# A change to a kernel

A Trainium2 kernel in raw Bass. Each change is traced through the code before it is run; then its result is given, and at the end why.

## The inputs

From the reference program:

~~~python
D_MODEL = 1024
BATCH = 1
SEQ = 128
DEPTH = 2
DEC_BATCH = 1
DEC_SEQ = 256
PAST_LEN = 128
GRID_W = 64
N_EVEN = (DEPTH + 1) // 2
N_ODD = DEPTH // 2
LRU_WIDTH = D_MODEL // 2
LRU_HEADS = 8
LRU_BLOCK = LRU_WIDTH // LRU_HEADS
LRU_C = 8.0
LRU_CONV = 4
SC_WIDTH = D_MODEL // 2
SC_CONV = 3
IN_WIDTH = 2 * LRU_WIDTH + 3 * SC_WIDTH
N_HEADS = 16
HEAD_DIM = D_MODEL // N_HEADS
WIN_R = 8
WIN_C = 16
Q_BLOCK = 128
D_FF = 2816
N_EXPERTS = 8
TOP_K = 2
EPS = 1e-6
NEG_INF = -1e30
kernel_name = "hybrid_diffusion_rglru_shortconv_natten_moe_step"
~~~

The reference program's inputs, by name, type and shape:

~~~text
x_prompt: float32 [1, 128, 1024]
x_sample: float32 [1, 256, 1024]
state_lru: float32 [1, 1, 2, 512]
cache_k: float32 [1, 1, 16, 128, 64]
cache_v: float32 [1, 1, 16, 128, 64]
c: float32 [1, 1024]
c_ctx: float32 [1024]
norm1_g: float32 [2, 1024]
norm2_g: float32 [2, 1024]
w_mod: float32 [2, 1024, 6144]
b_mod: float32 [2, 6144]
w_in: float32 [1, 1024, 2560]
lru_conv_w: float32 [1, 4, 512]
lru_conv_b: float32 [1, 512]
lru_wa: float32 [1, 2, 8, 64, 64]
lru_ba: float32 [1, 2, 512]
lru_wx: float32 [1, 2, 8, 64, 64]
lru_bx: float32 [1, 2, 512]
lru_lam: float32 [1, 2, 512]
sc_conv_w: float32 [1, 3, 512]
sc_conv_b: float32 [1, 512]
w_out: float32 [1, 1024, 1024]
ffn_w_gate: float32 [1, 1024, 2816]
ffn_w_up: float32 [1, 1024, 2816]
ffn_w_down: float32 [1, 2816, 1024]
w_qkv: float32 [1, 1024, 3072]
w_o: float32 [1, 1024, 1024]
rpb: float32 [1, 16, 15, 31]
w_router: float32 [1, 1024, 8]
moe_w_gate: float32 [1, 8, 1024, 2816]
moe_w_up: float32 [1, 8, 1024, 2816]
moe_w_down: float32 [1, 8, 2816, 1024]
final_g: float32 [1024]
~~~

## The kernel

This version passes the check below. Parts that the changes do not touch are left out, as marked.

~~~python
from contextlib import ExitStack
import numpy as np
import concourse.bass as bass
from concourse import mybir
F32 = mybir.dt.float32
F32R = mybir.dt.float32r
I32 = mybir.dt.int32
U32 = mybir.dt.uint32
ALU = mybir.AluOpType
ACT = mybir.ActivationFunctionType
AX_X = mybir.AxisListType.X
P = 128
D = 1024
KC = D // P
T_PROMPT, T_SAMPLE = 128, 256
TILES = (T_PROMPT + T_SAMPLE) // P
GRID_W = 64
HEADS, HD = 16, 64
WIN_C, RPB_R, RPB_C = 16, 15, 31
LRU_W = 512
LC = LRU_W // P
# ... lines 22 to 26 left out
STEPS = len(WIDTH)
PIECES = 4
# ... lines 29 to 31 left out
GAP = 2
W = T_PROMPT + GAP + T_SAMPLE
S0 = T_PROMPT + GAP
TOK = [0, S0, S0 + P]
SLOT = 6144
SLOTS = 3
UNIT = 2048
# ... lines 39 to 41 left out
    at = 0
# ... lines 43 to 52 left out
SHIFT_SCALE = 2 * KC
# ... lines 54 to 74 left out
def hybrid_step(nc, consts, x_prompt, x_sample, state_lru, cache_k, cache_v, c, c_ctx, norm1_g, norm2_g,
# ... lines 76 to 80 left out
    with ctx:
        def sb(name, shape, dt=F32):
            return ctx.enter_context(nc.sbuf_tensor(name, shape, dt))
        def sem(name):
            return ctx.enter_context(nc.semaphore(name))
# ... lines 86 to 89 left out
        mod_extra = sb("mod_extra", [P, UNIT])
        k_sb = sb("k_sb", [P, N_CONST])
        vec_rows = sb("vec_rows", [P, 2, P])
# ... lines 93 to 98 left out
        stats = sb("stats", [P, 8, 4])
# ... lines 100 to 102 left out
        with ExitStack() as first:
            work = first.enter_context(nc.sbuf_tensor("work", [P, WORK], F32))
            xn = first.enter_context(nc.sbuf_tensor("xn", [P, KC * W], F32))
            hn_t = first.enter_context(nc.sbuf_tensor("hn_t", [P, KC, W], F32))
# ... lines 107 to 111 left out
        def at(off, *dims):
            n = int(np.prod(dims))
            v = work[:, off:off + n]
            if len(dims) == 2:
                v = v.rearrange("p (a b) -> p a b", a=dims[0])
            if len(dims) == 3:
                v = v.rearrange("p (a b c) -> p a b c", a=dims[0], b=dims[1])
            return v
        ident = k_sb[:, C_ID:C_ID + P]
        before = k_sb[:, C_BEFORE:C_BEFORE + P]
        ones = k_sb[:, C_ONES:C_ONES + P]
        xn_tok = xn[:, 0:TILES * D].rearrange("p (t d) -> p t d", t=TILES)
# ... lines 124 to 143 left out
        mod_bias = at(SPLIT + GROUP, GROUP)[0:2, :]
        st_rows = at(SPLIT + 2 * GROUP, P)
# ... lines 146 to 158 stand in the diff
        sums = at(o + 3 * D, TILES, HEADS)
        mx = at(o + 3 * D + 48, 2, 1)
        nmx = at(o + 3 * D + 50, 2, 1)
        assert o + 3 * D + 52 <= WORK
# ... lines 163 to 193 left out
        ps = ctx.enter_context(nc.psum_tensor("ps", [P, 8, 512], F32))
        s_const, s_x, s_vec, s_bd, s_cache, s_bias, s_router = (sem("ld_" + n) for n in
# ... lines 196 to 205 left out
        vec_t, cols_ok, cond_ok = sem("vec_turned"), sem("cols_ok"), sem("cond_ok")
        mod_ok = sem("mod_ok")
# ... lines 208 to 214 stand in the diff
        gap_ok, bdz = sem("gap_ok"), sem("bd_zeroed")
        pj = sem("proj_done")
# ... lines 217 to 222 left out
        out_ps, res_ok = sem("mix_product"), sem("residual_ok")
# ... lines 224 to 228 left out
        ffn_done = sem("ffn_done")
        qk_ps, qk_ok, v_ps, v_ok = sem("qk_ps"), sem("qk_ok"), sem("v_ps"), sem("v_ok")
# ... lines 231 to 239 stand in the diff
        idx_ok, gathered, xg_turned, xgt_d, xgt_a = (
            [sem(n + k) for k in "ab"] for n in ("idx_ok", "gathered", "xg_turned", "xg_t_dve_", "xg_t_act_"))
        done, y_d, y_a, y_st = ([sem(n + k) for k in "ab"] for n in ("expert_done_", "y_dve_", "y_act_", "y_stored_"))
        collected = sem("collected")
# ... lines 244 to 250 stand in the diff
        F_IN, F_OUT, F_FFN = 0, 5, 7
# ... lines 252 to 282 left out
        def down_raw(s, j):
            return ring[:, s, 4096:4096 + WIDTH[j] // P * D].rearrange("p (f d) -> p f d", d=D)
        def split_piece(j, s, part, n):
            k = slice(n * KC // PIECES, (n + 1) * KC // PIECES)
# ... lines 287 to 289 left out
            return slice(START[j], START[j] + WIDTH[j])
# ... lines 291 to 297 stand in the diff
                items.append((kind, m, eng))
        ev_n = []
        nd = na = 0
        for kind, m, eng in items:
# ... lines 302 to 304 left out
        for n, (kind, m, eng) in enumerate(items):
            first_item.setdefault(kind, n)
        PB = 6
        units = [(t, h) for t in (1, 2, 0) for h in range(HEADS)]
        def reverse(v):
            return v.rearrange("p (t q) -> p t q", t=2)[:, :, ::-1]
        def by_tile(v):
            return v.rearrange("p (t q) -> p t q", t=2)
        block = ctx.enter_context(nc.Block())
        @block.sync
        def _(sp):
            def fill(n, dst, src):
                if n >= SLOTS:
                    sp.wait_ge(*last_use(n - SLOTS))
                sp.dma_start(dst, src).then_inc(ring_full[slot_of(n)], 16)
            def mod_group(src, g, first):
                for s in range(4):
                    if not first:
                        sp.wait_ge(mod_used, g * 4 + (s - 3))
                    sp.dma_start(mod_slot(s).rearrange("p (k f) -> p k f", k=KC),
# ... lines 325 to 336 stand in the diff
            for f in range(2):
# ... lines 338 to 340 left out
            for j in range(STEPS):
# ... lines 342 to 344 left out
                sp.dma_start(gate_up_raw(s, j)[:, 1], wu[:, :, cols_of(j)]).then_inc(ring_full[s], 16)
                if j == 0:
                    sp.wait_ge(mod_used, 48)
                if j >= SLOTS:
                    sp.wait_ge(down_used, j - SLOTS + 1)
                sp.dma_start(down_raw(s, j), wd[:, START[j] // P:(START[j] + WIDTH[j]) // P]).then_inc(down_full[s], 16)
            wq = w_qkv[0].rearrange(kview, p=P)
            for f in range(6):
                g = QKV_ORDER[f]
                fill(F_QKV + f, slab(F_QKV + f), wq[:, :, g * 512:(g + 1) * 512])
                if f == SLOTS - 1:
                    sp.wait_ge(out_ps, 2 * TILES)
                    sp.wait_ge(lo_ok, PIECES * STEPS)
                    for h in range(HEADS):
                        for rl in range(2):
                            first = (h * RPB_R + 4 + rl) * RPB_C + (WIN_C - 1) - (GRID_W - 1)
                            src = bass.AP(rpb.tensor, first, [[1, GRID_W], [RPB_C, 6], [1, GRID_W]])
# ... lines 362 to 416 left out
        def _(pool):
            n_chain = [0]
            def ordered(ins):
                n_chain[0] += 1
                ins.then_inc(chain_p, 1)
                pool.wait_ge(chain_p, n_chain[0])
# ... lines 423 to 488 left out
        def _(act):
            n_chain = [0]
            def ordered(ins):
                n_chain[0] += 1
                ins.then_inc(chain_a, 1)
                act.wait_ge(chain_a, n_chain[0])
# ... lines 495 to 509 left out
            for dst, src in rows:
                act.dma_start(dst, src).then_inc(s_vec, 16)
            act.dma_start(x[:, 0, :], x_prompt[0]).then_inc(s_x, 16)
            act.dma_start(x[:, 1:3, :], x_sample[0].rearrange("(t p) d -> p t d", p=P)).then_inc(s_x, 16)
            act.wait_ge(bdz, 1)
            for d in range(2):
                for g, wt in enumerate((lru_wa, lru_wx)):
                    for b in range(2):
                        dst = bd[64 * b:64 * b + 64, (2 * d + g) * LC:(2 * d + g + 1) * LC, 64 * b:64 * b + 64]
                        src = wt[0, d].rearrange("(c b) i j -> b i c j", b=2)[b]
                        act.dma_start(dst, src).then_inc(s_bd, 16)
# ... lines 521 to 524 left out
            def mod_out(*groups):
                for g in groups:
                    if g:
                        act.wait_ge(mod_stored, 16 * g)
                    for hf in range(2):
                        act.wait_ge(mod_used, 4 * g + 2 * hf + 2)
# ... lines 531 to 542 stand in the diff
                    squares(n)
                act.wait_ge(var_ok, n + 1)
# ... lines 545 to 550 stand in the diff
                    if ci % 2:
                        act.wait_ge(nt_done, n * KC + ci + 1)
                        for g, (lo, hi, plo) in enumerate(((0, T_PROMPT, 0), (S0, W, P))):
                            ins = act.activation(hn_t[:, ci, lo:hi], ps[:, ci, plo:plo + hi - lo], ACT.Identity,
                                                 bias=modv[:, base + ci, g:g + 1], scale=gains[:, ci, g:g + 1])
                        ins.then_inc(hn_act, 1)
            def gate_in(n):
                at_ = (n // 2) * MODS + (3 * (n % 2) + 2) * D
                if n:
                    act.wait_ge(res_ok, n * TILES)
                else:
                    act.wait_ge(mod_stored, 16 * (2 * MODS // GROUP))
                for g in range(2):
# ... lines 564 to 574 stand in the diff
                if m == 0 and kind in mods_before:
                    mod_out(*mods_before[kind])
                act.wait_ge(pj, n + 1)
                src = ps[:, n % PB, 0:W]
                if kind == "c":
                    act.wait_ge(gap_ok, 3)
                    ins = act.activation(cvpad[:, m, 2:2 + W], src, ACT.Copy)
# ... lines 582 to 591 left out
                if kind == "gate" and m == 15:
                    act.wait_ge(lam_ok, 1)
                    for d in range(2):
                        if d:
                            act.wait_ge(mix_ok, 1)
                        act.wait_ge(ev_a, [v for (s, v), it in zip(ev_n, items) if it[:2] == ("gate", 15)][0])
                        for ch in range(LC):
                            act.activation(dec[:, ch, :], gr[d][:, ch, :], ACT.Exp,
                                           scale=lamk[:, d * LC + ch:d * LC + ch + 1])
                        for ch in range(LC):
                            ins = act.activation(gr[d][:, ch, :], gr[d][:, ch, :], ACT.Tanh,
                                                 scale=lamk[:, d * LC + ch:d * LC + ch + 1])
# ... lines 604 to 611 stand in the diff
            for dst in (*busy, y_rows[EXPERTS * TILES * P:, :]):
                dst = dst.rearrange("(p r) (q f) -> p (r q) f", p=P, f=256)
                act.dma_start(dst, zeros[:, :].unsqueeze(1).to_broadcast([P, dst.shape[1], 256])).then_inc(y_zero, 16)
            act.wait_ge(st_r, 1)
            act.dma_start(new_state[0, 0].rearrange("d (r p) -> (d r) p", p=P), st_rows[0:8, :]).then_inc(st_out, 16)
            def split_high(j, s):
                for n in range(PIECES):
                    raw, high = split_piece(j, s, 0, n)
                    act.activation(high, raw, ACT.Copy).then_inc(hi_ok, 1)
            def split_high_ffn(j):
                n = F_FFN + j
                act.wait_ge(ring_full[slot_of(n)], filled(n))
                split_high(j, slot_of(n))
# ... lines 625 to 631 stand in the diff
            act.wait_ge(hn_act, 2 * 4)
# ... lines 633 to 638 stand in the diff
                act.activation(buf[0][:, 0:WIDTH[j]], ps[:, 0, 0:WIDTH[j]], ACT.Silu).then_inc(silu_ok[k], 1)
            for j in range(STEPS):
                for k in range(TILES):
                    silu(k, j, j, ffn_buf)
                if j + 2 < STEPS:
                    split_high_ffn(j + 2)
            norm(2)
            gate_in(2)
            for n in range(16):
                if n % 2:
# ... lines 649 to 655 stand in the diff
                                       scale=HD ** -0.5).then_inc(qk_ok, 1)
            for n in range(6):
                if n % 2:
                    act.wait_ge(v_ps, n + 1)
                    f, t = n // 3, n % 3
                    act.activation(v_tok[:, t, f * 512:(f + 1) * 512], ps[:, n, :], ACT.Copy).then_inc(v_ok, 1)
            act.wait_ge(v_ok, 3)
            act.wait_ge(v_dve_ok, 3)
            act.dma_start(new_v[0, 0].rearrange("h s d -> s h d"),
                          v_tok[:, 0, :].rearrange("p (h d) -> p h d", h=HEADS)).then_inc(st_kv, 16)
            act.wait_ge(kt_ok, 1)
            act.dma_start(new_k[0, 0].rearrange("h s d -> s h d"),
# ... lines 668 to 697 stand in the diff
                    act.wait_ge(hk_ps, n + 1)
                    t, hf = n // 2, n % 2
                    act.activation(xn_tok[:, t, hf * 512:(hf + 1) * 512], ps[:, n, :], ACT.Copy).then_inc(hk_ok, 1)
                    act.wait_ge(hk_ok, t + 1)
                    act.wait_ge(hk_dve, t + 1)
                    act.dma_start(hn_rows[t * P:(t + 1) * P, :], xn_tok[:, t, :]).then_inc(hk_st, 16)
            act.wait_ge(st_kv, 32)
# ... lines 705 to 708 left out
            act.activation(dv, dv, ACT.Exp).then_inc(exp_v, 1)
# ... lines 710 to 714 left out
            def turned_in(k, count):
                act.wait_ge(xg_turned[k], count)
# ... lines 717 to 777 left out
        def _(dve):
            n_chain = [0]
            def ordered(ins):
                n_chain[0] += 1
                ins.then_inc(chain_d, 1)
                dve.wait_ge(chain_d, n_chain[0])
            def col(name, n):
                return cols[:, COL[name] + n:COL[name] + n + 1]
            def mod_columns(a, b, bank):
                dve.wait_ge(vec_t, 2 if a == 0 else 3)
                dve.tensor_copy(modv[:, a:b, :],
                                ps[:, bank, 0:2 * P].rearrange("p (g m) -> p m g", g=2)[:, 0:b - a, :]).then_inc(mod_ok, 1)
            def set_gains(n):
# ... lines 791 to 795 left out
                dve.scalar_tensor_tensor(out=gains[:, :, :], in0=modv[:, base:base + 8, :], scalar=1.0,
                                         in1=cols[:, g0:g0 + 8].unsqueeze(2).to_broadcast([P, 8, 2]),
                                         op0=ALU.add, op1=ALU.mult).then_inc(gains_ok, 1)
            def norm(n):
                if n < 4:
                    set_gains(n)
                dve.wait_ge(ssq_ok, TILES * (n + 1))
# ... lines 803 to 812 stand in the diff
                for ci in range(0, KC, 2):
                    dve.wait_ge(nt_done, n * KC + ci + 1)
                    for g, (lo, hi, plo) in enumerate(((0, T_PROMPT, 0), (S0, W, P))):
# ... lines 816 to 824 stand in the diff
                        b = ps[:, bank(t, hf), :]
                        dve.tensor_tensor(b, b, gate_b[:, min(t, 1), lo:hi], ALU.mult).then_inc(chain_d, 1)
                        n_chain[0] += 1
                    dve.wait_ge(chain_d, n_chain[0])
                    for hf in range(2):
                        lo, hi = hf * 512, hf * 512 + 512
                        ins = dve.tensor_tensor(x[:, t, lo:hi], x[:, t, lo:hi], ps[:, bank(t, hf), :], ALU.add)
                        if hf == 0:
                            n_chain[0] += 1
                            ins.then_inc(chain_d, 1)
                        else:
                            ins.then_inc(res_ok, 1)
            dve.wait_ge(vec_t, 1)
            dve.tensor_copy(cols[:, 0:N_COLS], ps[:, 0, 0:N_COLS]).then_inc(cols_ok, 1)
            dve.wait_ge(cols_ok, 1)
# ... lines 840 to 846 stand in the diff
            dve.wait_ge(lam_e, 2)
            ordered(dve.tensor_scalar(lamk, lamz, 2.0, None, ALU.add))
            ordered(dve.reciprocal(lamk, lamk))
# ... lines 850 to 860 left out
            for m in range(LC):
                n = first_item["x"] + m
                dve.wait_ge(pj, n + 1)
                dve.tensor_copy(xpad[:, m, 2:2 + W], ps[:, n % PB, 0:W]).then_inc(ev_d, 1)
# ... lines 865 to 921 left out
            def split_low(j, s, count, pieces):
                for n in pieces:
                    raw, high = split_piece(j, s, 0, n)
                    _, low = split_piece(j, s, 1, n)
                    dve.wait_ge(hi_ok, count + (n + 1))
# ... lines 927 to 934 stand in the diff
            norm(1)
            dve.wait_ge(nt_done, 2 * KC)
            for t in range(TILES):
                tok = slice(TOK[t], TOK[t] + P)
# ... lines 939 to 944 stand in the diff
                dve.tensor_tensor(buf[1][:, 0:w], buf[0][:, 0:w], ps[:, 0, w:2 * w], ALU.mult).then_inc(h_ok[k], 1)
            def hidden_turned(k, j, count, buf):
                w = WIDTH[j]
                dve.wait_ge(h_turned[k], count + 1)
                dve.tensor_copy(buf[2][:, 0:w // P, :], ps[:, 1, 0:w].rearrange("p (f t) -> p f t", t=P))\
                    .then_inc(ht_ok[k], 1)
            for j in range(STEPS):
                for k in range(TILES):
                    ahead = k == TILES - 1 and j + 2 < STEPS
                    hidden(k, j, j, ffn_buf)
                    if ahead:
                        split_low_ffn(j + 2, range(0, PIECES // 2))
# ... lines 957 to 969 stand in the diff
                                      ALU.mult).then_inc(qk_dve, 1)
            dve.wait_ge(kt_ps, 1)
            dve.tensor_copy(k_out, ps[:, 6:8, :].rearrange("p a b -> p (a b)")).then_inc(kt_ok, 1)
            for n in range(0, 6, 2):
                dve.wait_ge(v_ps, n + 1)
                f, t = n // 3, n % 3
# ... lines 976 to 981 stand in the diff
                dve.wait_ge(sc_ps, u + 1)
                if u >= 2:
                    dve.wait_ge(p_ok, u - 1)
                if t:
                    j0 = 6 * h + 2 - 2 * (t - 1)
                    dve.tensor_tensor(s_buf[:, u % 2, 0:256].rearrange("p (a b) -> p a b", a=4),
                                      ps[:, u % 2, 0:256].rearrange("p (a b) -> p a b", a=4),
                                      bias[:, j0:j0 + 4, :], ALU.add).then_inc(s_ok, 1)
                    dve.tensor_copy(s_buf[:, u % 2, 256:384], ps[:, u % 2, 256:384]).then_inc(s_ok, 1)
                else:
                    dve.sem_inc(s_ok, 1)
                    dve.tensor_copy(s_buf[:, u % 2, 0:P], ps[:, u % 2, 0:P]).then_inc(s_ok, 1)
# ... lines 994 to 1019 stand in the diff
                dve.wait_ge(hk_ps, n + 1)
                t, hf = n // 2, n % 2
                dve.tensor_copy(xn_tok[:, t, hf * 512:(hf + 1) * 512], ps[:, n, :]).then_inc(hk_dve, 1)
            dve.wait_ge(lg_ps, 1)
            dve.wait_ge(st_kv, 32)
# ... lines 1025 to 1124 left out
            for t in range(TILES):
# ... lines 1126 to 1130 left out
                dve.tensor_tensor(x[:, t, :], x[:, t, :], a, ALU.add).then_inc(res_ok, 1)
            dve.wait_ge(res_ok, 4 * TILES)
            norm(4)
            dve.wait_ge(s_fin, 16)
            for t in range(TILES):
                dve.scalar_tensor_tensor(out=xn_tok[:, t, :], in0=x[:, t, :], scalar=stats[:, 4, t:t + 1], in1=fin_b,
                                         op0=ALU.mult, op1=ALU.mult).then_inc(y_fin, 1)
        @block.tensor
        def _(pe):
# ... lines 1140 to 1150 stand in the diff
            def mod_groups(lo, hi):
                with pe.Fori(lo, hi) as g:
                    for s in range(4):
                        if s % 2 == 0:
                            pe.wait_ge(mod_copied, g * 2 + (s // 2 + 1))
                        pe.wait_ge(mod_full[s], g * 16 + 16)
                        wt = mod_slot(s).rearrange("p (k f) -> p k f", k=KC)
                        for k in range(KC):
# ... lines 1159 to 1168 stand in the diff
            pe.wait_ge(s_const, 16)
# ... lines 1170 to 1183 stand in the diff
                if kind == "gate":
                    if n == first_item["gate"]:
                        pe.wait_ge(s_bd, 16 * 8)
                    pe.wait_ge(xc_ok, m % 4 + 1)
                    pe.matmul(ps[:, n % PB, 0:W], bd[:, m, :], xc[:, m % 4, :], start=True, stop=True).then_inc(pj, 1)
                    continue
                f = fill_n[kind]
                if m == 0:
                    full(F_IN + f)
                for k in range(KC):
                    ins = pe.matmul(ps[:, n % PB, 0:W], slab(F_IN + f)[:, k, m * P:(m + 1) * P], hn_t[:, k, :],
# ... lines 1195 to 1201 stand in the diff
                    full(n)
                    for t in range(TILES):
                        for k in range(KC):
                            ins = pe.matmul(ps[:, bank(t, f), :], lhs[:, k, TOK[t]:TOK[t] + P], slab(n)[:, k, :],
                                            start=(k == 0), stop=(k == KC - 1))
                        if f == 1:
                            ins.then_inc(out_ps, 1)
# ... lines 1209 to 1215 stand in the diff
            turn(ps[0:8, 7, 0:P], st8).then_inc(st_t, 1)
            pe.wait_ge(y_ok, 1)
            product(0, F_OUT, y_t, lambda t, f: 3 * f + t)
            def gate_up(j, hi, lo, k):
                w = WIDTH[j]
                for c_ in range(KC):
                    for n, (xt, part) in enumerate(((hi, 0), (hi, 1), (lo, 0))):
# ... lines 1223 to 1225 left out
            def turn_hidden(k, j, count, buf):
                pe.wait_ge(h_ok[k], count + 1)
# ... lines 1228 to 1230 left out
            def down(s, j, k, count, buf):
                pe.wait_ge(ht_ok[k], count + 1)
# ... lines 1233 to 1290 left out
            for k in range(KC):
                ins = turn(ps[:, 6 + k // 4, (k % 4) * P:(k % 4 + 1) * P], kc_tok[:, k * P:(k + 1) * P])
            ins.then_inc(ctx_t, 1)
            pe.wait_ge(ctx_d, 1)
            pe.wait_ge(ctx_ok, 1)
            pe.wait_ge(v_dve_ok, 3)
# ... lines 1297 to 1303 stand in the diff
                    if u >= 2:
# ... lines 1305 to 1344 stand in the diff
            pe.wait_ge(s_router, 16)
            for t in range(TILES):
                for k in range(KC):
                    ins = pe.matmul(ps[:, 6, t * 8:(t + 1) * 8], hn_t[:, k, TOK[t]:TOK[t] + P], router[:, k, :],
                                    start=(k == 0), stop=(k == KC - 1))
            ins.then_inc(lg_ps, 1)
            for n in range(6):
                t, hf = n // 2, n % 2
# ... lines 1353 to 1444 left out
~~~

## The check

Each version is built for the chip and then run in the instruction-level simulator with its race detector on. The run must end, and the outputs must be finite and agree with the reference within bounds. A version can fail by a data race, a semaphore race, a deadlock, NaN or inf, wrong values, a read of memory that it has not written, or a refusal by the build. The simulator fills memory that was never written with NaN and refuses most reads of bytes that still belong to an earlier tile.

## Change 1, to the kernel above

~~~diff
--- before.py
+++ after.py
@@ -146,13 +146,13 @@
         bias = at(0, HEADS * 6, GRID_W)
         o = HEADS * 6 * GRID_W
         q_t = at(o, KC, W)
-        kk_t = at(o + KC * W, KC, W)
-        v_tok = at(o + 2 * KC * W, TILES, D)
+        kk_t = at(o + KC * W, KC, W + P)
+        kc_t = kk_t[:, :, W:W + P]
+        v_tok = at(o + 2 * KC * W + D, TILES, D)
         o += 2 * KC * W + TILES * D
-        kc_t = at(o, KC, P)
         vc = at(o + D, D)
         s_buf = mod_extra[:, 0:768].rearrange("p (a b) -> p a b", a=2)
-        p_buf = mod_extra[:, 768:1536].rearrange("p (a b) -> p a b", a=2)
+        p_buf = mod_extra[:, 768:1920].rearrange("p (a b) -> p a b", a=3)
         pt_buf = at(o + 2 * D, 2, 384)
         kc_tok = at(o + 2 * D, D)
         k_out = xn[:, 0:D]
@@ -208,7 +208,8 @@
         mod_copied, mod_bias_in, mod_row_ok, mod_stored, mod_in = (sem("mod_" + n) for n in
             ("copied", "bias_in", "row_ok", "stored", "rows_in"))
         gains_ok = sem("gains_ok")
-        ssq_ok, std_ok, xn_ok = sem("ssq_ok"), sem("std_ok"), sem("xn_ok")
+        ssq_ok, std_ok, rms_ok = sem("ssq_ok"), sem("std_ok"), sem("rms_ok")
+        xn_ok, xn_act = sem("xn_ok"), sem("xn_act_ok")
         var_ok = sem("var_ok")
         nt_done = sem("norm_turned")
         hn_dve, hn_act = sem("hn_dve"), sem("hn_act")
@@ -231,9 +232,9 @@
         kt_ps, kt_ok, ctx_t, ctx_ok = sem("kt_ps"), sem("kt_ok"), sem("ctx_turned"), sem("ctx_ok")
         st_kv = sem("st_kv")
         bias_ok = sem("bias_ok")
-        sc_ps, s_ok, max_ok, p_ok, pt_ps, pt_ok, pv = (sem(n) for n in
-            ("score_ps", "score_ok", "max_ok", "prob_ok", "prob_turned", "prob_t_ok", "pv_done"))
-        o_ok, ot_ps, ot_ok = sem("o_ok"), sem("o_turned"), sem("o_t_ok")
+        sc_ps, s_ok, max_ok, p_ok, pn_ok, pt_ps, pt_ok, pv = (sem(n) for n in
+            ("score_ps", "score_ok", "max_ok", "exp_ok", "prob_ok", "prob_turned", "prob_t_ok", "pv_done"))
+        o_ok = sem("o_ok")
         hk_ps, hk_ok, hk_st = sem("hn_tok_ps"), sem("hn_tok_ok"), sem("hn_tok_stored")
         lg_ps, mask_ok, rk_ps, rk_ok = sem("logit_ps"), sem("mask_ok"), sem("rank_ps"), sem("rank_ok")
         hot_ok, hot_used, route_ok = sem("hot_ok"), sem("hot_used"), sem("route_ok")
@@ -244,7 +245,7 @@
         rounds_over = sem("stores_over")
         y_fin, st_y = sem("y_fin"), sem("st_y")
         v_dve_ok, hk_dve, top_ok, y_ok = sem("v_dve_ok"), sem("hn_tok_dve"), sem("top_ok"), sem("mixer_y_ok")
-        qk_dve, ctx_d, ot_d, ffn_ps = sem("qk_dve_ok"), sem("ctx_dve_ok"), sem("o_t_dve"), sem("ffn_ps")
+        qk_dve, ctx_d = sem("qk_dve_ok"), sem("ctx_dve_ok")
         exp_v, st_r, gather_go = sem("gate_exp"), sem("state_rows"), sem("gather_go")
         zero_ok, y_zero = sem("zero_ok"), sem("y_rows_zeroed")
         chain_d, chain_a, chain_p = sem("dve_order"), sem("act_order"), sem("pool_order")
@@ -291,7 +292,7 @@
         kview = "(k p) f -> p k f"
         IN_ORDER = [0, 3, 4, 2, 1]
         QKV_ORDER = [2, 3, 0, 1, 4, 5]
-        MOD_SPLIT = [(0, 2), (2, 4), (4, 6), (6, 8), (8, 10), (10, 12)]
+        MOD_SPLIT = {"x": (4, 6), "c": (6, 8), "v": (8, 10), "b": (10, 12), "g": ()}
         items = []
         for g, (kind, eng) in enumerate((("x", "d"), ("c", "a"), ("gate", "a"), ("v", "d"), ("b", "a"), ("g", "a"))):
             for m in range(16 if kind == "gate" else 4):
@@ -325,12 +326,15 @@
                                  src(s)).then_inc(mod_full[s], 16)
             w0, w1 = (w_mod[l].rearrange(kview, p=P) for l in range(2))
             mod_group(lambda s: w0[:, :, s * 256:(s + 1) * 256], 0, True)
-            mod_group(lambda s: w0[:, :, (4 + s) * 256:(5 + s) * 256], 1, False)
+            with sp.Fori(1, 4) as g:
+                mod_group(lambda s: w0[:, :, bass.ds((g * 4 + s) * 256, 256)], g, False)
             win = w_in[0].rearrange(kview, p=P)
             for f in range(5):
                 g = IN_ORDER[f]
                 fill(F_IN + f, slab(F_IN + f), win[:, :, g * 512:(g + 1) * 512])
-                lo, hi = MOD_SPLIT[f + 1]
+                if not MOD_SPLIT["xcvbg"[f]]:
+                    continue
+                lo, hi = MOD_SPLIT["xcvbg"[f]]
                 wl, off = (w0, 0) if hi <= 6 else (w1, 6)
                 with sp.Fori(lo, hi) as g:
                     mod_group(lambda s: wl[:, :, bass.ds(((g - off) * 4 + s) * 256, 256)], g, False)
@@ -531,12 +535,18 @@
                         act.activation(mod_row[:, 512 * hf:512 * hf + 512], ps[0:2, 6 + hf, :],
                                        ACT.Copy).then_inc(mod_copied, 1)
             def squares(n):
-                if n == 0:
-                    act.wait_ge(s_x, 32)
-                else:
-                    act.wait_ge(res_ok, n * TILES)
                 for t in range(TILES):
-                    act.activation(xn_tok[:, t, :], x[:, t, :], ACT.Square,
+                    if n == 0:
+                        act.wait_ge(s_x, 32)
+                    else:
+                        act.wait_ge(res_ok, (n - 1) * TILES + t + 1)
+                    if n in (0, 4):
+                        dropped = xn_tok[:, t, :]
+                    else:
+                        dropped = mod_extra[:, (t % 2) * D:(t % 2 + 1) * D]
+                        if t == 2:
+                            act.wait_ge(ssq_ok, TILES * n + 1)
+                    act.activation(dropped, x[:, t, :], ACT.Square,
                                    accum_out=stats[:, n, t:t + 1]).then_inc(ssq_ok, 1)
             def norm(n):
                 if n:
@@ -545,6 +555,10 @@
                 act.activation(stats[:, n, 0:3], stats[:, n, 0:3], ACT.Sqrt).then_inc(std_ok, 1)
                 if n == 4:
                     return
+                act.wait_ge(rms_ok, n + 1)
+                act.activation(xn_tok[:, 1, :], x[:, 1, :], ACT.Copy, scale=stats[:, n, 1:2]).then_inc(xn_act, 1)
+                if n == 0:
+                    mod_out(3)
                 act.wait_ge(gains_ok, n + 1)
                 base = (n // 2) * 48 + (n % 2) * 24
                 for ci in range(KC):
@@ -564,11 +578,11 @@
                     act.dma_start(gate_b[:, g, :], mod_rows[g, at_:at_ + D].partition_broadcast(P)).then_inc(gb_ok, 16)
             act.sem_inc(mod_copied, 2)
             squares(0)
-            mod_out(0, 1)
+            mod_out(0, 1, 2)
             norm(0)
             act.wait_ge(lam_e, 1)
             act.activation(lamz, lamz, ACT.Exp).then_inc(lam_e, 1)
-            mods_before = {"c": (2, 3), "gate": (4, 5), "g": (8, 9)}
+            mods_before = {"c": (4, 5), "gate": (6, 7), "g": (10, 11)}
             for n, (kind, m, eng) in enumerate(items):
                 if eng != "a":
                     continue
@@ -604,8 +618,7 @@
                         ins.then_inc(tanh_ok, 1)
                         act.wait_ge(m_ok, d + 1)
                         act.activation(gr[d], gr[d], ACT.Sqrt).then_inc(root_ok, 1)
-                        mod_out(6 + d)
-            mod_out(10, 11)
+                        mod_out(8 + d)
             gate_in(0)
             act.wait_ge(zero_ok, 1)
             busy = [y_rows[(e * TILES + 1) * P:(e + 1) * TILES * P, :] for e in range(EXPERTS)]
@@ -625,7 +638,6 @@
             act.wait_ge(y_ok, 1)
             act.wait_ge(st_t, 1)
             split_high_ffn(0)
-            split_high_ffn(1)
             norm(1)
             act.wait_ge(nt_done, 2 * KC)
             act.wait_ge(hn_dve, 2 * 4)
@@ -633,6 +645,7 @@
             for t in range(TILES):
                 act.activation(hn_hi[:, :, TOK[t]:TOK[t] + P], hn_t[:, :, TOK[t]:TOK[t] + P],
                                ACT.Copy).then_inc(hx_hi, 1)
+            split_high_ffn(1)
             gate_in(1)
             def silu(k, j, count, buf):
                 act.wait_ge(gu_ready[k], count + 1)
@@ -649,7 +662,7 @@
                     act.wait_ge(qk_ps, n + 1)
                     m = n % 8
                     if n < 8:
-                        act.activation(kk_t[:, m, :], ps[:, n % 6, 0:W], ACT.Copy).then_inc(qk_ok, 1)
+                        act.activation(kk_t[:, m, 0:W], ps[:, n % 6, 0:W], ACT.Copy).then_inc(qk_ok, 1)
                     else:
                         act.activation(q_t[:, m, 0:P], ps[:, n % 6, 0:P], ACT.Copy, scale=HD ** -0.5)
                         act.activation(by_tile(q_t[:, m, S0:W]), reverse(ps[:, n % 6, S0:W]), ACT.Copy,
@@ -668,30 +681,23 @@
                           k_out.rearrange("p (h d) -> p h d", h=HEADS)).then_inc(st_kv, 16)
             act.wait_ge(ctx_t, 1)
             act.activation(kc_t[:, 4:8, :], ps[:, 7, :].rearrange("p (a b) -> p a b", a=4), ACT.Copy).then_inc(ctx_ok, 1)
+            def prob_turned(u):
+                n = 384 if units[u][0] else P
+                act.wait_ge(pt_ps, u + 1)
+                if u >= 2:
+                    act.wait_ge(pv, u - 1)
+                act.activation(pt_buf[:, u % 2, 0:n], ps[:, 2 + u % 2, 0:n], ACT.Copy).then_inc(pt_ok, 1)
             for u, (t, h) in enumerate(units):
                 n = 384 if t else P
                 act.wait_ge(max_ok, u + 1)
+                if u >= 3:
+                    act.wait_ge(pt_ps, u - 2)
+                act.activation(p_buf[:, u % 3, 0:n], s_buf[:, u % 2, 0:n], ACT.Exp, bias=nmx[:, u % 2, :],
+                               accum_out=sums[:, t, h:h + 1]).then_inc(p_ok, 1)
                 if u >= 2:
-                    act.wait_ge(pt_ps, u - 1)
-                act.activation(p_buf[:, u % 2, 0:n], s_buf[:, u % 2, 0:n], ACT.Exp, bias=nmx[:, u % 2, :],
-                               accum_out=sums[:, t, h:h + 1]).then_inc(p_ok, 1)
-                if u >= 1:
-                    tp, _ = units[u - 1]
-                    np_ = 384 if tp else P
-                    act.wait_ge(pt_ps, u)
-                    if u >= 3:
-                        act.wait_ge(pv, u - 2)
-                    act.activation(pt_buf[:, (u - 1) % 2, 0:np_], ps[:, 2 + (u - 1) % 2, 0:np_], ACT.Copy)\
-                        .then_inc(pt_ok, 1)
-            u = len(units)
-            act.wait_ge(pt_ps, u)
-            act.wait_ge(pv, u - 2)
-            act.activation(pt_buf[:, (u - 1) % 2, 0:P], ps[:, 2 + (u - 1) % 2, 0:P], ACT.Copy).then_inc(pt_ok, 1)
-            for ci in range(KC):
-                if ci % 2:
-                    act.wait_ge(ot_ps, ci + 1)
-                    act.activation(hn_t[:, ci, 0:T_PROMPT], ps[:, ci, 0:P], ACT.Copy)
-                    act.activation(by_tile(hn_t[:, ci, S0:W]), reverse(ps[:, ci, P:384]), ACT.Copy).then_inc(ot_ok, 1)
+                    prob_turned(u - 2)
+            prob_turned(len(units) - 2)
+            prob_turned(len(units) - 1)
             norm(3)
             for n in range(6):
                 if n % 2:
@@ -803,10 +809,11 @@
                 st = stats[:, n, 0:3]
                 dve.tensor_scalar(st, st, 1.0 / D, EPS, ALU.mult, ALU.add).then_inc(var_ok, 1)
                 dve.wait_ge(std_ok, n + 1)
-                ordered(dve.reciprocal(st, st))
+                dve.reciprocal(st, st).then_inc(rms_ok, 1)
+                dve.wait_ge(rms_ok, n + 1)
                 if n == 4:
                     return
-                for t in range(TILES):
+                for t in (0, 2):
                     dve.tensor_scalar(xn_tok[:, t, :], x[:, t, :], stats[:, n, t:t + 1], None, ALU.mult).then_inc(xn_ok, 1)
                 base = (n // 2) * 48 + (n % 2) * 24
                 dve.wait_ge(gains_ok, n + 1)
@@ -816,9 +823,9 @@
                         ins = dve.tensor_scalar(hn_t[:, ci, lo:hi], ps[:, ci, plo:plo + hi - lo],
                                                 gains[:, ci, g:g + 1], modv[:, base + ci, g:g + 1], ALU.mult, ALU.add)
                     ins.then_inc(hn_dve, 1)
-            def residual(n, bank):
+            def residual(n, bank, tiles=range(TILES)):
                 dve.wait_ge(gb_ok, 32 * (n + 1))
-                for t in range(TILES):
+                for t in tiles:
                     dve.wait_ge(out_ps, n * TILES + t + 1)
                     for hf in range(2):
                         lo, hi = hf * 512, hf * 512 + 512
@@ -840,7 +847,7 @@
             lam = cols[:, COL["lam"]:COL["lam"] + 2 * LC]
             ordered(dve.scalar_tensor_tensor(out=lamz, in0=lam, scalar=-1.0, in1=lam, op0=ALU.mult, op1=ALU.min))
             dve.tensor_scalar(lamp, lam, -1.0, 0.0, ALU.mult, ALU.max).then_inc(lam_e, 1)
-            mod_columns(0, SHIFT_SCALE, 6)
+            mod_columns(0, SHIFT_SCALE, 0)
             dve.wait_ge(mod_ok, 1)
             dve.wait_ge(s_x, 32)
             norm(0)
@@ -927,8 +934,7 @@
                     dve.tensor_tensor(low, raw, high.bitcast(F32), ALU.subtract).then_inc(lo_ok, 1)
             def split_low_ffn(j, pieces):
                 split_low(j, slot_of(F_FFN + j), PIECES * j, pieces)
-            for j in range(2):
-                split_low_ffn(j, range(PIECES))
+            split_low_ffn(0, range(PIECES))
             mod_columns(SHIFT_SCALE, 96, 6)
             residual(0, lambda t, hf: 3 * hf + t)
             dve.wait_ge(mod_ok, 2)
@@ -939,6 +945,7 @@
                 dve.wait_ge(hx_hi, t + 1)
                 dve.tensor_tensor(hn_lo[:, :, tok], hn_t[:, :, tok], hn_hi[:, :, tok].bitcast(F32),
                                   ALU.subtract).then_inc(hx_lo, 1)
+            split_low_ffn(1, range(PIECES))
             def hidden(k, j, count, buf):
                 w = WIDTH[j]
                 dve.wait_ge(silu_ok[k], count + 1)
@@ -957,13 +964,15 @@
                     hidden_turned(k, j, j, ffn_buf)
                     if ahead:
                         split_low_ffn(j + 2, range(PIECES // 2, PIECES))
-            residual(1, lambda t, hf: 2 + 2 * t + hf)
+                    if j == STEPS - 1 and k:
+                        residual(1, lambda t, hf: 2 + 2 * t + hf, (k - 1,))
+            residual(1, lambda t, hf: 2 + 2 * t + hf, (TILES - 1,))
             norm(2)
             for n in range(0, 16, 2):
                 dve.wait_ge(qk_ps, n + 1)
                 m = n % 8
                 if n < 8:
-                    dve.tensor_copy(kk_t[:, m, :], ps[:, n % 6, 0:W]).then_inc(qk_dve, 1)
+                    dve.tensor_copy(kk_t[:, m, 0:W], ps[:, n % 6, 0:W]).then_inc(qk_dve, 1)
                 else:
                     dve.tensor_scalar(q_t[:, m, 0:P], ps[:, n % 6, 0:P], HD ** -0.5, None, ALU.mult)
                     dve.tensor_scalar(by_tile(q_t[:, m, S0:W]), reverse(ps[:, n % 6, S0:W]), HD ** -0.5, None,
@@ -976,6 +985,17 @@
                 dve.tensor_copy(v_tok[:, t, f * 512:(f + 1) * 512], ps[:, n, :]).then_inc(v_dve_ok, 1)
             dve.wait_ge(ctx_t, 1)
             dve.tensor_copy(kc_t[:, 0:4, :], ps[:, 6, :].rearrange("p (a b) -> p a b", a=4)).then_inc(ctx_d, 1)
+            def divide(u):
+                t, h = units[u]
+                n = 384 if t else P
+                dve.wait_ge(p_ok, u + 1)
+                ordered(dve.reciprocal(sums[:, t, h:h + 1], sums[:, t, h:h + 1]))
+                dve.tensor_scalar(p_buf[:, u % 3, 0:n], p_buf[:, u % 3, 0:n], sums[:, t, h:h + 1], None,
+                                  ALU.mult).then_inc(pn_ok, 1)
+            def output_in(ti, tt):
+                dve.wait_ge(pv, HEADS * (ti + 1))
+                src = ps[:, 4 + 2 * (ti % 2):6 + 2 * (ti % 2), :].rearrange("p a (c q) -> p (a c) q", q=P)
+                dve.tensor_copy(hn_t[:, :, TOK[tt]:TOK[tt] + P], src[:, :, ::-1] if tt else src).then_inc(o_ok, 1)
             dve.wait_ge(bias_ok, 1)
             for u, (t, h) in enumerate(units):
                 n = 384 if t else P
@@ -994,26 +1014,14 @@
                 dve.wait_ge(s_ok, 2 * u + 2)
                 ordered(dve.tensor_reduce(mx[:, u % 2, :], s_buf[:, u % 2, 0:n], AX_X, ALU.max))
                 dve.tensor_scalar(nmx[:, u % 2, :], mx[:, u % 2, :], -1.0, None, ALU.mult).then_inc(max_ok, 1)
+                if u:
+                    divide(u - 1)
                 for ti, tt in enumerate((1, 2)):
                     if u == HEADS * (ti + 1) + 4:
-                        dve.wait_ge(p_ok, HEADS * (ti + 1))
-                        ordered(dve.reciprocal(sums[:, tt, :], sums[:, tt, :]))
-                        dve.wait_ge(pv, HEADS * (ti + 1))
-                        dve.wait_ge(st_kv, 32)
-                        dve.tensor_tensor(xn_tok[:, tt, :].rearrange("p (h d) -> p h d", h=HEADS),
-                                          ps[:, 4 + 2 * ti:6 + 2 * ti, :].rearrange("p a (h d) -> p (a h) d", d=HD),
-                                          sums[:, tt, :].unsqueeze(2).to_broadcast([P, HEADS, HD]),
-                                          ALU.mult).then_inc(o_ok, 1)
-            dve.wait_ge(p_ok, len(units))
-            ordered(dve.reciprocal(sums[:, 0, :], sums[:, 0, :]))
-            dve.wait_ge(pv, len(units))
-            dve.tensor_tensor(xn_tok[:, 0, :].rearrange("p (h d) -> p h d", h=HEADS),
-                              ps[:, 4:6, :].rearrange("p a (h d) -> p (a h) d", d=HD),
-                              sums[:, 0, :].unsqueeze(2).to_broadcast([P, HEADS, HD]), ALU.mult).then_inc(o_ok, 1)
-            for ci in range(0, KC, 2):
-                dve.wait_ge(ot_ps, ci + 1)
-                dve.tensor_copy(hn_t[:, ci, 0:T_PROMPT], ps[:, ci, 0:P])
-                dve.tensor_copy(by_tile(hn_t[:, ci, S0:W]), reverse(ps[:, ci, P:384])).then_inc(ot_d, 1)
+                        output_in(ti, tt)
+            divide(len(units) - 1)
+            output_in(2, 0)
+            dve.wait_ge(st_kv, 32)
             residual(2, lambda t, hf: 3 * hf + t)
             norm(3)
             for n in range(0, 6, 2):
@@ -1140,11 +1148,15 @@
             def turn(dst, src):
                 return pe.transpose(dst, src, ident[0:src.shape[0], 0:src.shape[0]])
             def norm(n):
-                pe.wait_ge(xn_ok, TILES * (n + 1))
-                for ci in range(KC):
-                    for t in range(TILES):
+                for t in range(TILES):
+                    if t == 1:
+                        pe.wait_ge(xn_act, n + 1)
+                    else:
+                        pe.wait_ge(xn_ok, 2 * n + 1 + t // 2)
+                    for ci in range(KC):
                         ins = turn(ps[:, ci, t * P:(t + 1) * P], xn_tok[:, t, ci * P:(ci + 1) * P])
-                    ins.then_inc(nt_done, 1)
+                        if t == TILES - 1:
+                            ins.then_inc(nt_done, 1)
             def hn_ready(n):
                 pe.wait_ge(hn_dve, 4 * (n + 1))
                 pe.wait_ge(hn_act, 4 * (n + 1))
@@ -1159,10 +1171,10 @@
                             ins = pe.matmul(ps[0:2, 6 + s // 2, (s % 2) * 256:(s % 2 + 1) * 256], cond[:, k, :],
                                             wt[:, k, :], start=(k == 0), stop=(k == KC - 1))
                         ins.then_inc(mod_used, 1)
-            def turn_mod_rows(n_rows, count):
+            def turn_mod_rows(n_rows, count, bank):
                 pe.wait_ge(mod_in, count)
                 for g in range(2):
-                    ins = turn(ps[:, 6, g * P:g * P + n_rows], vec_rows[0:n_rows, g, :])
+                    ins = turn(ps[:, bank, g * P:g * P + n_rows], vec_rows[0:n_rows, g, :])
                 ins.then_inc(vec_t, 1)
             def full(n):
                 pe.wait_ge(ring_full[slot_of(n)], filled(n))
@@ -1170,14 +1182,15 @@
             pe.wait_ge(s_vec, 16 * 12)
             turn(ps[:, 0, 0:N_COLS], vec_rows[0:N_COLS, 0, :]).then_inc(vec_t, 1)
             pe.wait_ge(cond_ok, 2)
-            mod_groups(0, 2)
-            turn_mod_rows(SHIFT_SCALE, 32)
+            mod_groups(0, 3)
+            turn_mod_rows(SHIFT_SCALE, 32, 0)
+            mod_groups(3, 4)
+            pe.wait_ge(mod_copied, 2 + 2 * 4)
             pe.wait_ge(mod_ok, 1)
             norm(0)
             hn_ready(0)
             pe.wait_ge(gap_ok, 3)
             fill_n = {"x": 0, "c": 1, "v": 2, "b": 3, "g": 4}
-            after = {"x": (2, 4), "c": (4, 6), "v": (6, 8), "b": (8, 10), "g": (10, 12)}
             for n, (kind, m, eng) in enumerate(items):
                 if n >= PB:
                     pe.wait_ge(*ev_n[n - PB])
@@ -1195,7 +1208,8 @@
                                     start=(k == 0), stop=(k == KC - 1))
                 ins.then_inc(pj, 1)
                 if m == 3:
-                    mod_groups(*after[kind])
+                    if MOD_SPLIT[kind]:
+                        mod_groups(*MOD_SPLIT[kind])
             def product(n_sub, base_fill, lhs, bank):
                 for f in range(2):
                     n = base_fill + f
@@ -1209,7 +1223,7 @@
                     if f == 0:
                         ins.then_inc(ring_free[slot_of(n)], 1)
                         if n == F_OUT:
-                            turn_mod_rows(96 - SHIFT_SCALE, 64)
+                            turn_mod_rows(96 - SHIFT_SCALE, 64, 6)
             pe.wait_ge(ev_a, ev_n[-1][1])
             pe.wait_ge(st_ok, 2)
             pe.wait_ge(mod_copied, 2 + 2 * (2 * MODS // GROUP))
@@ -1297,7 +1311,7 @@
             pe.wait_ge(v_ok, 3)
             pe.wait_ge(s_vc, 16)
             n_units = len(units)
-            for u in range(n_units + 2):
+            for u in range(n_units + 3):
                 if u < n_units:
                     t, h = units[u]
                     r, ci = 64 * (h % 2), h // 2
@@ -1305,40 +1319,33 @@
                         pe.wait_ge(s_ok, 2 * (u - 1))
                     q = q_t[r:r + 64, ci, TOK[t]:TOK[t] + P]
                     if t:
-                        pe.matmul(ps[:, u % 2, 0:256], q, kk_t[r:r + 64, ci, S0:W], start=True, stop=True)
-                        ins = pe.matmul(ps[:, u % 2, 256:384], q, kc_t[r:r + 64, ci, :], start=True, stop=True)
+                        ins = pe.matmul(ps[:, u % 2, 0:384], q, kk_t[r:r + 64, ci, S0:W + P], start=True, stop=True)
                     else:
                         ins = pe.matmul(ps[:, u % 2, 0:P], q, kk_t[r:r + 64, ci, 0:P], start=True, stop=True)
                     ins.then_inc(sc_ps, 1)
-                if 1 <= u <= n_units:
-                    w_ = u - 1
+                if 2 <= u <= n_units + 1:
+                    w_ = u - 2
                     tp = units[w_][0]
-                    pe.wait_ge(p_ok, w_ + 1)
+                    pe.wait_ge(pn_ok, w_ + 1)
                     if w_ >= 2:
                         pe.wait_ge(pt_ok, w_ - 1)
                     for b in range(3 if tp else 1):
-                        ins = turn(ps[:, 2 + w_ % 2, b * P:(b + 1) * P], p_buf[:, w_ % 2, b * P:(b + 1) * P])
+                        ins = turn(ps[:, 2 + w_ % 2, b * P:(b + 1) * P], p_buf[:, w_ % 3, b * P:(b + 1) * P])
                     ins.then_inc(pt_ps, 1)
-                if u >= 2:
-                    w_ = u - 2
+                if u >= 3:
+                    w_ = u - 3
                     tp, hp = units[w_]
                     ti = w_ // HEADS
                     if ti == 2 and hp == 0:
                         pe.wait_ge(o_ok, 1)
                     pe.wait_ge(pt_ok, w_ + 1)
                     vs = [v_tok[:, 1, :], v_tok[:, 2, :], vc] if tp else [v_tok[:, 0, :]]
-                    b0 = 4 + 2 * (ti % 2) + hp // 8
+                    b0, c0, r0 = 4 + 2 * (ti % 2) + hp // 8, hp // 2 % 4 * P, HD * (hp % 2)
                     for b, vv in enumerate(vs):
-                        ins = pe.matmul(ps[:, b0, (hp % 8) * HD:(hp % 8 + 1) * HD], pt_buf[:, w_ % 2, b * P:(b + 1) * P],
-                                        vv[:, hp * HD:(hp + 1) * HD], start=(b == 0), stop=(b == len(vs) - 1))
+                        ins = pe.matmul(ps[r0:r0 + HD, b0, c0:c0 + P], vv[:, hp * HD:(hp + 1) * HD],
+                                        pt_buf[:, w_ % 2, b * P:(b + 1) * P], start=(b == 0), stop=(b == len(vs) - 1))
                     ins.then_inc(pv, 1)
             pe.wait_ge(o_ok, 3)
-            for ci in range(KC):
-                for t in range(TILES):
-                    ins = turn(ps[:, ci, t * P:(t + 1) * P], xn_tok[:, t, ci * P:(ci + 1) * P])
-                ins.then_inc(ot_ps, 1)
-            pe.wait_ge(ot_d, 4)
-            pe.wait_ge(ot_ok, 4)
             product(2, F_O, hn_t, lambda t, f: 3 * f + t)
             norm(3)
             hn_ready(3)
~~~

### Trace

1. Hunks in diff order.
- Layout: `kk_t` rows become W+P, `kc_t` is its tail, `v_tok` moves by D, `p_buf` gets three slots.
- Semaphores: new `rms_ok`, `xn_act`, `pn_ok`; gone `ot_ps`, `ot_ok`, `ot_d`, `ffn_ps`.
- `MOD_SPLIT` becomes a dict; SP loads mod groups 1 to 3 before `w_in`.
- ACT: `squares` waits per tile and drops into `mod_extra`; `norm` writes `xn_tok` tile 1; `mod_out` order moves; `split_high_ffn(1)` is later; K eviction is `0:W`; probabilities lag by two.
- DVE: tiles 0 and 2 of `xn_tok`; `residual` by tile; mod columns from bank 0; `split_low_ffn(1)` later; `divide`, `output_in`.
- PE: `norm` loops by tile; mod groups regrouped; one score matmul of 384; PV gives the transposed output; the output transposes are removed.

2. Layout. `kk_t` takes 8*(386+128) = 4112 = KC*W + D, so it ends at o+2*KC*W+D, where `v_tok` starts. `v_tok` ends at the new o plus D, where `vc` starts. The old `kc_t` bytes are absorbed and the total is unchanged. `p_buf` ends at 1920, below UNIT 2048.

3. Does the single score matmul cover the right keys? `S0:W + P` is 130:514, or 384 columns: 256 sample, then 128 context from `kc_t`. That is the order of `s_buf`. 384 fp32 fit a bank. K columns are written by `0:W`, the tail by the two `kc_t` copies, and PE waits for `ctx_d` and `ctx_ok`.

4. Mod pipeline, start. ACT adds 2 to `mod_copied`. PE groups 0, 1, 2 need 1..6; ACT gives 4, 6, 8 after groups 0, 1, 2. Then `turn_mod_rows(SHIFT_SCALE, 32, 0)` writes bank 0, since bank 6 may still hold group 2. The earlier reader of bank 0 is the `cols` copy; PE has waited `cond_ok` 2, whose producer is left out. DVE reads bank 0 and signals `mod_ok`, which PE awaits before `norm(0)`.

5. Can group 3 block? PE `mod_groups(3, 4)` needs 7 and 8, both present. It then waits `mod_copied` 10, from `mod_out(3)` inside ACT `norm(0)`. That follows `var_ok` and `rms_ok`; DVE reaches both after `vec_t` 2, which PE signalled before group 3. There is no cycle. `mod_out(3)` needs `mod_stored` 48; the storing code is left out.

6. Later groups. After x PE runs 4,5 and ACT takes them before c; after c 6,7, taken before gate; after v 8,9, taken in the tail of gate 15. Group 9 needs count 20, from `mod_out(8)`; PE's v items need evictions 18..21 only, already done. After b come 10,11, taken before g; group 11 needs 24, from `mod_out(10)`, and b evictions precede it on ACT. Final count is 26 = 2+2*12. On SP, group 4 s=0 waits `mod_used` 13, met by group 3. The `continue` at g skips nothing else, since the next line is the `for f in range(2)` loop. `w0` serves groups up to 5 and `w1` from 6 with off 6, so the columns are right.

7. Norm counts. DVE raises `xn_ok` twice per norm. PE waits 2n+1, `xn_act` n+1, 2n+2: for n=3, 7, 4, 8. `nt_done` rises only at t=2, so ci is complete at n*8+ci+1. Writing all eight banks with t=0 first needs them all free: `xn_ok` follows residual n-1 on DVE, and banks 6,7 at n=0 are covered by the `mod_copied` wait.

8. Is ACT's write of `xn_tok` tile 1 ordered? At n=0 its own square of that tile passed through `ssq_ok`, DVE and `var_ok`. At n=3 `k_out` is tile 0 only, and DVE waits `st_kv` 32 before writing that. The scale AP is a [P,1] fp32 pointer; the Trainium skill's ScalarE page allows [128,1] pointer scales, though the skill's page on the ScalarE activation tables notes special operand handling for Copy. A refusal there cannot be shown.

9. `mod_extra` as dump. n=1: all 48 `mod_used` were awaited by ACT through `mod_out(11)`. n=3: exp inputs and `p_buf` readers are closed by `pt_ps` 48. t=2 over t=0 waits `ssq_ok` 3n+1. At n=2 the square of tile 0 may start at `res_ok` 4 while DVE works on tile 2's hidden; where `ffn_buf` lies is left out. At n=4 the square of tile 0 into `xn_tok` starts at `res_ok` 10 while DVE still reads `a` of tiles 1 and 2; its place is left out too. Both stay open, not shown as faults.

10. Early `residual(1)`. At k=1 of the last step DVE waits `out_ps` 4, needing tile 0's last `down`. PE's order there is unseen; a hang would need turn(2) ahead of down(0). `gb_ok` 64 comes from `gate_in(1)`, issued before the first `silu`. Banks 2,3 differ from the 4..7 still accumulating.

11. Splits. `hi_ok` runs 1..4 for step 0 and 5..8 for step 1 on both sides. Both moved calls stand after the hx work, and neither waits on the other's later work.

12. Attention start. DVE u=0: no divide. u=1: `divide(0)` waits `p_ok` 1. PE u=2: scores 2 wait `s_ok` 2, transposes 0 wait `pn_ok` 1. ACT u=2: exp 2, then `prob_turned(0)` waits `pt_ps` 1. PE u=3: `pt_ok` 1, PV 0. ACT u=3: slot 0 of `p_buf` is rewritten after `pt_ps` 1. Does `divide` read the sum too early? `p_ok` rides on the exp with `accum_out`, and the reciprocal is `ordered`.

13. Middle trip. DVE u=20 waits `pv` 16: PE trip 18 needs `s_ok` 34, `pn_ok` 17 and `pt_ok` 16, from DVE trips 16, 17 and ACT trip 17. All lie behind trip 20. `pt_buf` reuse waits `pv` u-1, which frees unit u-2. Banks 2,3 reuse waits `pt_ok` w-1. Banks 4,5 for units 32+ wait `o_ok` 1, the ti=0 copy.

14. End. PE trips run to 50: transposes 47 at 49 after `pn_ok` 48, PV 47 at 50 after `pt_ok` 48. ACT's last `prob_turned(47)` needs `pt_ps` 48, `pv` 46, the latter at PE trip 48. `output_in(2, 0)` waits `pv` 48, and product waits `o_ok` 3.

15. Values. out[d,q] = sum over keys of V[k,d]*PT[k,q], M=64 at rows 0 or 64, a legal column tile. Head hp lands in chunk (hp//8)*4 + hp//2%4 = hp//2, row 64*(hp%2), the layout of `hn_t`. Sample queries were reversed per tile; `src[:, :, ::-1]` undoes it, tile 0 not. `start` clears only the bank's two written quadrants, per the PSUM page of the Trainium skill, and groups run one after another. Normalising P before PV is the same mathematics.

16. `hn_t` is rewritten at u=20; its last readers are the V products, earlier in PE order than `pv` 16. The removed `ffn_ps` has no printed use.

17. Weighing. No printed line yields a fault. The riskiest new access is the PV output in banks 4..7 copied straight into `hn_t`; `dve.wait_ge(pv, HEADS * (ti + 1))` and `pe.wait_ge(o_ok, 1)` close it. What remains is aliasing in unseen lines (early squares at n=2 and n=4), which would be a race. The forecast is a pass.

Verdict before the run: it passes the check (chance of passing: 72 in 100).

### Result

The version passed the check.

## Why change 1 passed

A near version failed with a data race:

~~~text
RaceCondition: Single-core race (core 0)
WRITE(xn) without proper synchronization with prior op READ(xn) that updates st_kv to 32, but this WRITE only waited on st_kv >= 0. The prior op is SDMA packets on HWDGE queue of Activation (qActDynamicHW) engines 0,1,2,3,4,5,6,7,8,9,10,11,12,13,14,15 (#41 on engine 0).
Prior Instruction I-1336 : ACT DMACopy wait:S[kt_ok]>=1 out=[dt.float32@out_3_dram_set:[[64, 128], [8192, 16], [1, 64]]] in=[dt.float32@xn_set:[[3088, 128], [64, 16], [1, 64]]] queue=qActDynamicHW mode=Copy oob_is_err=True cce_op=AluOpType.bypass single_packet=False ant_dge_precooked=True  update:S[st_kv]+=16
[cut]
~~~

From that version to this one (the hunks that bear on the fault; 6 others are left out):

~~~diff
--- before.py
+++ after.py
@@ -1024,4 +1022,5 @@
             divide(len(units) - 1)
             output_in(2, 0)
+            dve.wait_ge(st_kv, 32)
             residual(2, lambda t, hf: 3 * hf + t)
             norm(3)
~~~

The tightest place is the reuse of `xn`. `k_out = xn[:, 0:D]` is the source of the `new_k` DMA, and the same columns are `xn_tok[:, 0, :]`, which `norm(3)` on DVE overwrites. The change removes the old output block, where `dve.wait_ge(st_kv, 32)` stood before the writes to `xn_tok`. `output_in` now writes `hn_t`, so the overwrite moves on to `norm(3)`.

The passing version keeps the order with `dve.wait_ge(st_kv, 32)` between `output_in(2, 0)` and `residual(2, ...)`. Two DMAs add 16 each, so 32 means both have finished.

The near version lacks that line. Its message names I-1336, waiting on `kt_ok`, reading `xn_set` with pitch 3088 and 16*64 = 1024 elements, and a write that "only waited on st_kv >= 0". The writer is cut off; likely it is the DVE `tensor_scalar` into `xn_tok[:, 0, :]`. ACT's scaled copy writes tile 1, and its squares for n=3 go to `mod_extra`.

The three-slot `p_buf` and the lag of two, which change 1 also brings, touch no part of `xn`; whether the near version has them is not shown, since 6 hunks are left out. The deciding rule, that an overwrite must be ordered after the DMA reading the bytes, is in the message. The Trainium skill's DMA page adds that only the full semaphore increment shows completion.

On a chip. No chip run of this version is shown, and a pass in the simulator leaves that open.

The trace in hindsight. The forecast was right. Step 8 decided it: "DVE waits `st_kv` 32 before writing that" closes the overlap of `k_out` with tile 0. Step 17 ranked the PV output as riskiest, though the near run failed on `xn`. The recounted numbers hold; 

The pass settles, for the checker, the pointer scale on Copy (step 8), the early squares at n=2 and n=4 (step 9) and the early `residual(1)` (step 10). Those steps rested on left-out lines or an unshown rule. Steps 4, 5 and 16 also leaned on unseen lines: the `cond_ok` producer, the `mod_stored` producer and the V products.

To carry over. When a rewrite removes a block that held a DMA-completion wait, find the next write to the DMA's source bytes under any alias and check that its engine still waits for the full count first, itself or through a chain of waits.
